# A change to a kernel

A Trainium2 kernel in Tile for eight cores. Each change is traced through the code before it is run; then its result is given, and at the end why.

## The inputs

From the reference program:

~~~python
D_MODEL = 1024
BATCH = 1
SEQ = 1024
DEPTH = 1
N_MIXERS = 2
FNET_GROUPS = 8
FNET_GROUP_DIM = D_MODEL // FNET_GROUPS
DIFF_HEADS = 8
DK = D_MODEL // (2 * DIFF_HEADS)
DV = 2 * DK
QK_WIDTH = DIFF_HEADS * 2 * DK
V_WIDTH = DIFF_HEADS * DV
Q_BLOCK = 128
ALIBI_MAX_BIAS = 8.0
D_FF = 2816
CONV_WIDTH = 3
LN_EPS = 1e-5
ALPHA = (2.0 * DEPTH) ** 0.25
BETA = (8.0 * DEPTH) ** -0.25
kernel_name = "hybrid_fnet_diffattn_encoder"
_drawn_inputs = setup_float32
def setup_float32(seed: int = 0) -> dict:
    key = jax.random.key(0)
    keys = iter(jax.random.split(key, 64))
    def nrm(shape, scale):
        return jax.random.normal(next(keys), shape, jnp.float32) * scale
    def gain(n):
        return 1.0 + nrm((n,), 0.02)
    d = {}
    d["x"] = nrm((BATCH, SEQ, D_MODEL), 1.0)
    d["c"] = nrm((BATCH, D_MODEL), 1.0)
    def ada(prefix):
        d[prefix + "ada_w"] = nrm((D_MODEL, 6 * D_MODEL), 0.5 * D_MODEL ** -0.5)
        d[prefix + "ada_b"] = nrm((6 * D_MODEL,), 0.01)
    def ln(name):
        d[name + "_g"] = gain(D_MODEL)
        d[name + "_b"] = nrm((D_MODEL,), 0.01)
    def ffn(prefix):
        d[prefix + "ffn_w_up"] = nrm((D_MODEL, 2 * D_FF), BETA * D_MODEL ** -0.5)
        d[prefix + "ffn_conv_w"] = nrm((CONV_WIDTH, 2 * D_FF), CONV_WIDTH ** -0.5)
        d[prefix + "ffn_conv_b"] = nrm((2 * D_FF,), 0.01)
        d[prefix + "ffn_w_down"] = nrm((D_FF, D_MODEL), BETA * D_FF ** -0.5)
    ada("l0_")
    d["l0_fnet_w_out"] = nrm((D_MODEL, D_MODEL), BETA * D_MODEL ** -0.5)
    ln("l0_ln_mix")
    ffn("l0_")
    ln("l0_ln_ffn")
    ada("l1_")
    w_qk = nrm((D_MODEL, 2 * QK_WIDTH), D_MODEL ** -0.5)
    w_v = nrm((D_MODEL, V_WIDTH), BETA * D_MODEL ** -0.5)
    d["l1_attn_w_in"] = jnp.concatenate([w_qk, w_v], axis=1)
    d["l1_attn_lambda_q1"] = nrm((DK,), 0.1)
    d["l1_attn_lambda_k1"] = nrm((DK,), 0.1)
    d["l1_attn_lambda_q2"] = nrm((DK,), 0.1)
    d["l1_attn_lambda_k2"] = nrm((DK,), 0.1)
    d["l1_attn_subln_g"] = gain(DV)
    d["l1_attn_w_out"] = nrm((V_WIDTH, D_MODEL), BETA * V_WIDTH ** -0.5)
    ln("l1_ln_mix")
    ffn("l1_")
    ln("l1_ln_ffn")
    return d
def setup_float32(seed=0):
    import zlib
    import numpy as np
    out = dict(_drawn_inputs(seed))
    spreads = {}
    factors = {'l0_ada_b': 8.0,
     'l0_ln_mix_g': 7.338,
     'l0_ln_mix_b': 14.852,
     'l0_ffn_conv_b': 64.0,
     'l0_ln_ffn_g': 8.004,
     'l0_ln_ffn_b': 16.336,
     'l0_ffn_w_up': 3.813,
     'l0_ffn_conv_w': 3.782,
     'l0_ffn_w_down': 3.751}
    for name, (base, spread) in spreads.items():
        noise = np.random.default_rng([zlib.crc32(name.encode()), seed]).standard_normal(out[name].shape)
        drawn = base * np.exp(spread * noise) if base else spread * noise
        out[name] = __import__('jax').numpy.asarray(drawn.astype(out[name].dtype))
    for name, factor in factors.items():
        out[name] = (out[name] * factor).astype(out[name].dtype)
    return out
def setup_inputs():
    return {k: jnp.asarray(v).astype(jnp.bfloat16) for k, v in setup_float32(0).items()}
~~~

## The kernel

This version passes the check below. Lines that stand in the diff are not repeated here, as marked.

~~~python
import math
import numpy as np
# ... lines 3 to 8 stand in the diff
OP = mybir.AluOpType
MESH = ("core_a", "core_b", "hbm")
G8 = [list(range(8))]
D = 1024
FF = 2816
FS = FF // 8
CH = [(0, 128), (128, 128), (256, 96)]
# ... lines 16 to 29 stand in the diff
    ch = np.concatenate([np.cos(a2) * norm, -np.sin(a2) * norm, np.sin(a2) * norm, np.eye(128)], axis=1)
    bf = ml_dtypes.bfloat16
# ... lines 32 to 238 stand in the diff
~~~

## The check

Each version is built for the chip and then run in the instruction-level simulator with its race detector on. The run must end, and the outputs must be finite and agree with the reference within bounds. A version can fail by a data race, a semaphore race, a deadlock, NaN or inf, wrong values, a read of memory that it has not written, or a refusal by the build. The simulator fills memory that was never written with NaN and refuses most reads of bytes that still belong to an earlier tile. Tile gives a tile its slot at its first write; tiles of one tag take their slots in the order in which the code first writes them, while other ready work may be reordered; a deadlock over slots is found when the kernel is built.

## Change 1, to the kernel above

~~~diff
--- before.py
+++ after.py
@@ -3,6 +3,12 @@
 import ml_dtypes
 import concourse.bass as bass
 from concourse import mybir
+from concourse.libnrt import (
+    TRN2_NUM_CORES_PER_NODE,
+    PhysicalAddress,
+    get_dma_mask_from_physical,
+    logical_to_physical_core_id,
+)
 BF = mybir.dt.bfloat16
 F32 = mybir.dt.float32
 AF = mybir.ActivationFunctionType
@@ -16,14 +22,18 @@
 EPS = 1e-5
 ALPHA = 2.0 ** 0.25
 def input_shard_spec():
-    return {"x": (None, MESH, None)}
-def _dft_tables():
-    s = np.arange(512)[:, None]
-    k = np.arange(513)[None, :]
-    ang = 2 * np.pi * ((s * k) % 1024) / 1024
-    c, sn = np.cos(ang), np.sin(ang)
-    seq = np.concatenate([c[:, 0:513:2], c[:, 1:512:2], sn[:, 0:512:2], sn[:, 1:512:2]], axis=1)
-    seq = seq.reshape(4, 128, 1025).transpose(1, 0, 2)
+    return {"x": (None, MESH, None), "l0_ada_b": (None,)}
+def _tables():
+    s = np.arange(256)[:, None]
+    m = np.arange(128)[None, :]
+    ang = lambda k: 2 * np.pi * ((s * k) % 1024) / 1024
+    blocks = []
+    for r in (1, 3, 0, 2):
+        c, sn = np.cos(ang(4 * m + r)), np.sin(ang(4 * m + r))
+        if r == 0:
+            sn[:, 0] = np.cos(ang(np.array([[512]])))[:, 0]
+        blocks += [c, sn]
+    seq = np.stack(blocks, axis=1).reshape(2, 128, 8, 128).transpose(1, 0, 2, 3)
     d = np.arange(128)
     a2 = 2 * np.pi * ((d[:, None] * d[None, :]) % 128) / 128
     norm = 1.0 / math.sqrt(1024 * 128)
@@ -32,207 +42,401 @@
     return np.ascontiguousarray(seq).astype(bf), ch.astype(bf)
 def kernel(tc, ins, outs):
     nc = tc.nc
-    seq_np, ch_np = _dft_tables()
+    seq_np, ch_np = _tables()
     seq_d = nc.inline_tensor(seq_np, name="dft_seq")
     ch_d = nc.inline_tensor(ch_np, name="dft_ch")
+    NOSYNC = mybir.DependencyInfo(mybir.DependencyClass.NoSync, mybir.DependencyReason.DATA)
+    SYNC = mybir.DependencyInfo(mybir.DependencyClass.Sync, mybir.DependencyReason.DATA)
+    ET = mybir.EngineType
     with tc.sbuf_pool(name="sb", bufs=1) as p, tc.psum_pool(name="ps", bufs=1) as pp:
         T = lambda shape, dt, name, tag=None: p.tile(shape, dt, name=name, tag=tag or name)
-        x = T([128, D], BF, "x")
-        nc.sync.dma_start(out=x[:], in_=ins["x"][0])
-        seq = T([128, 4, 1025], BF, "seq")
-        nc.sync.dma_start(out=seq[:], in_=seq_d[:, :, :])
-        cT = T([128, 8], BF, "cT")
-        nc.scalar.dma_start(out=cT[:], in_=ins["c"][0].rearrange("(k p) -> p k", p=128))
-        chm = T([128, 512], BF, "chm")
-        nc.scalar.dma_start(out=chm[:], in_=ch_d[:, :])
-        cd, nsd, psd, ident = (chm[:, i * 128:(i + 1) * 128] for i in range(4))
-        pid = nc.sync.partition_id()
-        ada = ins["l0_ada_w"].rearrange("(k p) n -> p k n", p=128)
-        adb = ins["l0_ada_b"]
-        a1 = T([128, 8, 2, 128], BF, "a1")
-        b1 = T([128, 2], BF, "b1")
-        a2 = T([128, 8, 512], BF, "a2")
-        b2 = T([128, 4], BF, "b2")
-        for j in range(2):
-            nc.sync.dma_start(out=a1[:, :, j, :], in_=ada[:, :, bass.ds(pid * 128 + j * 1024, 128)])
-            nc.sync.dma_start(out=b1[:, j:j + 1], in_=adb[bass.ds(pid * 128 + j * 1024, 128)].rearrange("(p o) -> p o", o=1))
-        nc.sync.dma_start(out=a2[:], in_=ada[:, :, bass.ds(pid * 512 + 2048, 512)])
-        nc.sync.dma_start(out=b2[:], in_=adb[bass.ds(pid * 512 + 2048, 512)].rearrange("(q p) -> p q", p=128))
-        wo = T([128, 8, D], BF, "wo")
-        for h in range(2):
-            nc.sync.dma_start(out=wo[:, 4 * h:4 * h + 4], in_=ins["l0_fnet_w_out"].rearrange("(g p) n -> p g n", p=128)[:, 4 * h:4 * h + 4])
-        gm = {}
-        for nm in ("l0_ln_mix_g", "l0_ln_mix_b", "l0_ln_ffn_g", "l0_ln_ffn_b"):
-            gm[nm] = T([128, D], BF, nm)
-            nc.sync.dma_start(out=gm[nm][:], in_=ins[nm][None, :].to_broadcast([128, D]))
-        cw = T([128, 2, 3, 4], BF, "cw")
-        nc.vector.memset(cw[:], 0.0)
-        for hf in range(2):
+        P = lambda shape, bank, name, dt=F32: pp.tile(shape, dt, name=name, tag=name, offset=bank * 2048)
+        last = [None]
+        after = [None]
+        def load(out, in_):
+            i = nc.sync.dma_start(out=out, in_=in_).ins
+            if last[0] is not None:
+                tc.add_manual_dep(i, last[0].name, NOSYNC, reason="load order")
+            if after[0] is not None:
+                tc.add_manual_dep(i, after[0].name, SYNC, reason="load start")
+                after[0] = None
+            last[0] = i
+            return i
+        hx = T([128, 8, 128], BF, "hx")
+        fr = T([128, 8, 128], BF, "fr")
+        ma = [T([128, 8, 3], F32, f"ma{i}") for i in range(2)]
+        hall = [T([128, 2, 8, 4, 64], BF, f"hall{a}") for a in range(2)]
+        gr = [T([128, 8, 128], BF, f"gr{t}") for t in range(3)]
+        al = T([128, 2, 8, 512], BF, "al")
+        def main(cc):
+            sems = iter(cc.sems)
+            def send(out, src, pattern, kind):
+                s = next(sems)
+                inc = cc.remote_dma_broadcast_einops(out, src, remote_sem=s, **{kind: pattern})
+                return lambda: cc.wait_inc(s, inc, acquire=[out])
+            A2A = ("R p S f -> S p R f", "rearrange")
+            AG = ("R p f -> S p R f", "repeat")
+            x = T([128, D], BF, "x")
+            for h in range(2):
+                load(x[:, h * 512:(h + 1) * 512], ins["x"][0, :, h * 512:(h + 1) * 512])
+            c8 = T([8, 128], BF, "c8")
+            nc.scalar.dma_start(out=c8[:], in_=ins["c"][0].rearrange("(k p) -> k p", p=128))
+            chm = T([128, 512], BF, "chm")
+            nc.scalar.dma_start(out=chm[:], in_=ch_d[:, :])
+            cd, ident = chm[:, 0:128], chm[:, 384:512]
+            pid = nc.sync.partition_id()
+            vpid = nc.vector.partition_id()
+            ada = ins["l0_ada_w"].rearrange("(k p) n -> p k n", p=128)
+            adb = ins["l0_ada_b"]
+            aw = [T([128, 8, 384], BF, f"aw{i}") for i in range(2)]
+            ab = [T([128, 3], BF, f"ab{i}") for i in range(2)]
+            def load_ada(i):
+                for h in range(2):
+                    load(aw[i][:, 4 * h:4 * h + 4], ada[:, 4 * h:4 * h + 4, bass.ds(pid * 384 + i * 3072, 384)])
+                load(ab[i][:], adb[bass.ds(pid * 384 + i * 3072, 384)].rearrange("(q p) -> p q", p=128))
+            load_ada(0)
+            dz = T([128, 512], BF, "dz")
+            nc.vector.memset(dz[:], 0.0)
+            eps_t = T([128, 2], F32, "eps_t")
+            nc.vector.memset(eps_t[:, 0:1], EPS)
+            nc.vector.memset(eps_t[:, 1:2], EPS / (ALPHA * ALPHA))
+            warm = T([128, 2], F32, "warm")
+            nc.scalar.activation(out=warm[:, 0:1], in_=eps_t[:, 0:1], func=AF.Sqrt)
+            def spin(n, bank, rhs=None):
+                t = P([128, 512], bank, f"spin{len(spins)}")
+                spins.append(t)
+                for _ in range(n):
+                    nc.tensor.matmul(t[:], dz[:, 0:128], dz[:] if rhs is None else rhs, start=True, stop=True)
+            spins = []
+            spin(10, 7)
+            st = T([128, 2, 6], F32, "st0")
+            for h in range(2):
+                nc.vector.bn_stats(out=st[:, h, :], in_=x[:, h * 512:(h + 1) * 512])
+            mv0 = T([128, 2], F32, "mv0")
+            rs0 = T([128, 1], F32, "rs0")
+            nc.vector.bn_aggr(out=mv0[:], in_=st[:])
+            nc.scalar.activation(out=rs0[:], in_=mv0[:, 1:2], func=AF.Sqrt, bias=eps_t[:, 0:1])
+            nc.vector.reciprocal(out=rs0[:], in_=rs0[:])
+            hn = T([128, D], BF, "hn")
+            hn_i = nc.vector.tensor_scalar(out=hn[:], in0=x[:], scalar1=mv0[:, 0:1], scalar2=rs0[:], op0=OP.subtract, op1=OP.mult).ins
+            wait_hx = send(hx[:], hn[:].rearrange("p (s f) -> p s f", s=8), *A2A)
+            cps = P([128, 8], 6, "cps", BF)
+            nc.tensor.transpose(cps[:], c8[:], chm[0:8, 384:392])
+            ct = T([128, 8], BF, "ct")
+            e8 = T([128, 8], F32, "e8")
+            ex = T([128, 8], F32, "ex")
+            n8 = T([128, 8], F32, "n8")
+            cs = T([128, 8], BF, "cs")
+            nc.scalar.copy(out=ct[:], in_=cps[:])
+            nc.scalar.activation(out=n8[:], in_=cps[:], func=AF.Copy, scale=-1.0)
+            nc.gpsimd.memset(e8[:], math.e)
+            nc.gpsimd.tensor_tensor(out=ex[:], in0=e8[:], in1=n8[:], op=OP.pow)
+            nc.vector.tensor_scalar(out=ex[:], in0=ex[:], scalar1=1.0, scalar2=None, op0=OP.add)
+            nc.vector.reciprocal(out=ex[:], in_=ex[:])
+            nc.vector.tensor_tensor(out=cs[:], in0=ex[:], in1=ct[:], op=OP.mult)
+            identf = T([128, 128], F32, "identf")
+            swapf = T([128, 128], F32, "swapf")
+            nc.scalar.copy(out=identf[:], in_=ident)
+            nc.scalar.copy(out=swapf[:, 0:64], in_=chm[:, 448:512])
+            nc.scalar.copy(out=swapf[:, 64:128], in_=chm[:, 384:448])
+            seq = T([128, 2, 8, 128], BF, "seq")
+            after[0] = hn_i
+            load(seq[:, :, 0:4], seq_d[:, :, 0:4])
+            load(seq[:, :, 4:8], seq_d[:, :, 4:8])
+            wo = T([128, 8, D], BF, "wo")
+            wod = ins["l0_fnet_w_out"].rearrange("(g p) n -> p g n", p=128)
+            def load_wo(a, b):
+                for g in range(a, b):
+                    load(wo[:, g], wod[:, g])
+            load_wo(0, 1)
+            def ada_vectors(i, bank):
+                mps = P([128, 3], bank, f"mps{i}")
+                for q in range(3):
+                    for k in range(8):
+                        nc.tensor.matmul(mps[:, q:q + 1], aw[i][:, k, q * 128:(q + 1) * 128], cs[:, k:k + 1], start=(k == 0), stop=(k == 7))
+                mo = T([128, 3], F32, f"mo{i}")
+                mo_i = nc.vector.tensor_tensor(out=mo[:], in0=mps[:], in1=ab[i][:], op=OP.add).ins
+                return ma[i][:].rearrange("p r q -> p (r q)"), send(ma[i][:], mo[:], *AG), mo_i
+            ma1, wait_ma1, mo_i = ada_vectors(0, 7)
+            after[0] = mo_i
+            load_wo(1, 6)
+            spin(4, 6)
+            wait_hx()
+            he = T([128, 4, 128], BF, "he")
+            ho = T([128, 4, 128], BF, "ho")
+            nb = T([128, 2, 128], BF, "nb")
+            hee = T([128, 2, 128], BF, "hee")
+            heo = T([128, 2, 128], BF, "heo")
+            nc.vector.tensor_tensor(out=ho[:], in0=hx[:, 0:4], in1=hx[:, 4:8], op=OP.subtract)
+            nc.vector.tensor_tensor(out=nb[:], in0=hx[:, 6:8], in1=hx[:, 2:4], op=OP.subtract)
+            nc.vector.tensor_tensor(out=he[:], in0=hx[:, 0:4], in1=hx[:, 4:8], op=OP.add)
+            nc.vector.tensor_tensor(out=hee[:], in0=he[:, 0:2], in1=he[:, 2:4], op=OP.add)
+            nc.vector.tensor_tensor(out=heo[:], in0=he[:, 0:2], in1=he[:, 2:4], op=OP.subtract)
+            a_, b_ = ho[:, 0:2], ho[:, 2:4]
+            Pt = T([128, 514], BF, "Pt")
+            Qt = T([128, 514], BF, "Qt")
+            nc.gpsimd.memset(Qt[:, 0:514:512], 0.0)
+            C1, S1, C3, S3, C0, S0, C2, S2 = range(8)
+            plans = [
+                ("po", 0, [[(a_, C1), (nb, S1)], [(a_, C3), (b_, S3)]]),
+                ("qo", 1, [[(a_, S1), (b_, C1)], [(a_, S3), (nb, C3)]]),
+                ("pe", 2, [[(hee, C0)], [(heo, C2)]]),
+                ("qe", 3, [[(hee, S0)], [(heo, S2)]]),
+            ]
+            sc1 = T([128, 1], F32, "sc1")
+            shv = T([128, 1], BF, "shv")
+            chs = T([128, 384], BF, "chs")
+            for nm, bank, groups in plans:
+                ps = P([128, 2, 128], bank, nm)
+                for q, terms in enumerate(groups):
+                    mm = [(src, tb, i) for src, tb in terms for i in range(2)]
+                    for n, (src, tb, i) in enumerate(mm):
+                        nc.tensor.matmul(ps[:, q, :], src[:, i, :], seq[:, i, tb, :], start=(n == 0), stop=(n == len(mm) - 1))
+                t4 = lambda t: t[:, 0:512].rearrange("p (m q) -> p q m", q=4)
+                if nm == "po":
+                    nc.scalar.copy(out=t4(Pt)[:, 1::2, :], in_=ps[:])
+                    wait_ma1()
+                    nc.vector.tensor_scalar(out=sc1[:], in0=ma1[:, bass.ds(vpid + 8, 1)], scalar1=1.0, scalar2=None, op0=OP.add)
+                    nc.vector.tensor_scalar(out=shv[:], in0=ma1[:, bass.ds(vpid, 1)], scalar1=1024.0, scalar2=None, op0=OP.mult)
+                    nc.vector.tensor_scalar(out=chs[:], in0=chm[:, 0:384], scalar1=sc1[:], scalar2=None, op0=OP.mult)
+                elif nm == "qo":
+                    nc.vector.tensor_copy(out=t4(Qt)[:, 1::2, :], in_=ps[:])
+                elif nm == "pe":
+                    nc.scalar.copy(out=t4(Pt)[:, 0::2, :], in_=ps[:])
+                else:
+                    nc.vector.tensor_copy(out=Pt[:, 512:513], in_=ps[:, 0, 0:1])
+                    nc.vector.tensor_copy(out=Qt[:, 4:512:4], in_=ps[:, 0, 1:128])
+                    nc.vector.tensor_copy(out=Qt[:, 2:512:4], in_=ps[:, 1, :])
+            fT = T([128, D], BF, "fT")
+            lo = P([128, 512], 4, "lo")
+            hi = P([128, 512], 5, "hi")
+            nc.tensor.matmul(lo[:], chs[:, 0:128], Pt[:, 0:512], start=True, stop=False)
+            nc.tensor.matmul(lo[:, 0:1], cd, shv[:], start=False, stop=False)
+            nc.tensor.matmul(lo[:], chs[:, 128:256], Qt[:, 0:512], start=False, stop=True)
+            nc.scalar.copy(out=fT[:, 0:512], in_=lo[:])
+            nc.tensor.matmul(hi[:], chs[:, 0:128], Pt[:, 512:0:-1], start=True, stop=False)
+            nc.tensor.matmul(hi[:], chs[:, 256:384], Qt[:, 512:0:-1], start=False, stop=True)
+            ft_i = nc.vector.tensor_copy(out=fT[:, 512:1024], in_=hi[:]).ins
+            wait_fr = send(fr[:], fT[:].rearrange("p (s f) -> p s f", s=8), *A2A)
+            def gate_rows(i, col, bank):
+                gc = T([128, 8], BF, f"gc{i}")
+                nc.vector.tensor_scalar(out=gc[:], in0=col, scalar1=1.0 / ALPHA, scalar2=None, op0=OP.mult)
+                g = T([128, 512], BF, f"gb{i}")
+                ps = P([128, 512], bank, f"gps{i}")
+                for c in range(4):
+                    for h in range(2):
+                        k = 4 * h + c
+                        nc.tensor.matmul(ps[h * 64:h * 64 + 64, c * 128:(c + 1) * 128], gc[:, k:k + 1].to_broadcast([128, 64]), ident, start=True, stop=True)
+                nc.scalar.copy(out=g[:], in_=ps[:])
+                return g
+            g1b = gate_rows(0, ma1[:, 16:24], 6)
+            spin(6, 0)
+            xh = T([128, 2, 512], BF, "xh")
+            gm = {nm: T([128, 512], BF, nm) for nm in ("mix_g", "mix_b", "ffn_g", "ffn_b")}
+            def load_gm(nm):
+                for h in range(2):
+                    load(gm[nm][h * 64:h * 64 + 64, :], ins["l0_ln_" + nm][None, h * 512:(h + 1) * 512].to_broadcast([64, 512]))
+            after[0] = ft_i
+            load_wo(6, 8)
+            for h in range(2):
+                load(xh[h * 64:h * 64 + 64], ins["x"][0].rearrange("(a q) d -> q a d", q=64)[:, :, h * 512:(h + 1) * 512])
+            load_ada(1)
+            load_gm("mix_g")
+            load_gm("mix_b")
+            cv = T([4, 2, FS], BF, "cv")
+            load(cv[0:3], ins["l0_ffn_conv_w"].rearrange("w (h f) -> w h f", h=2)[:, :, bass.ds(pid * FS, FS)])
+            load(cv[3:4], ins["l0_ffn_conv_b"][None, :].rearrange("w (h f) -> w h f", h=2)[:, :, bass.ds(pid * FS, FS)])
+            wu = T([128, 8, 2, FS], BF, "wu")
+            wud = ins["l0_ffn_w_up"].rearrange("(k p) (h n) -> p k h n", p=128, h=2)
+            KO = [0, 4, 1, 5, 2, 6, 3, 7]
+            def load_wu(ks):
+                for k in ks:
+                    load(wu[:, k], wud[:, k, :, bass.ds(pid * FS, FS)])
+            load_wu(KO[:4])
+            def norm(t, bank, src, which):
+                s6 = T([128, 6], F32, "s6" + t)
+                sp = P([128, 2, 6], bank, "sp" + t)
+                mv = T([128, 2], F32, "mv" + t)
+                rs = T([128, 1], F32, "rs" + t)
+                nc.vector.bn_stats(out=s6[:], in_=src)
+                nc.tensor.matmul(sp[:, 0, :], identf[:], s6[:], start=True, stop=True)
+                nc.tensor.matmul(sp[:, 1, :], swapf[:], s6[:], start=True, stop=True)
+                yield
+                nc.vector.bn_aggr(out=mv[:], in_=sp[:])
+                nc.scalar.activation(out=rs[:], in_=mv[:, 1:2], func=AF.Sqrt, bias=eps_t[:, which:which + 1])
+                yield
+                nc.vector.reciprocal(out=rs[:], in_=rs[:])
+                n = T([128, 512], BF, "n" + t)
+                nc.vector.tensor_scalar(out=n[:], in0=src, scalar1=mv[:, 0:1], scalar2=rs[:], op0=OP.subtract, op1=OP.mult)
+                yield n
+            def residual(t, bank, ps, base, gate, g, b, out, hot):
+                z = T([128, 512], BF, "z" + t)
+                nc.vector.tensor_tensor(out=z[:], in0=ps[:], in1=gate[:], op=OP.mult)
+                yield
+                nc.vector.tensor_tensor(out=z[:], in0=z[:], in1=base, op=OP.add)
+                if hot is not None:
+                    spin(2, hot, z[:])
+                yield
+                for n in norm(t, bank, z[:], 1):
+                    yield
+                if hot is not None:
+                    spin(2, hot, n[:])
+                nc.vector.tensor_tensor(out=n[:], in0=n[:], in1=gm[g][:], op=OP.mult)
+                yield
+                nc.vector.tensor_tensor(out=out, in0=n[:], in1=gm[b][:], op=OP.add)
+                if hot is not None:
+                    spin(2, hot, out)
+                yield
+            def staggered(chains, lag):
+                live = [[c, i * lag] for i, c in enumerate(chains)]
+                while live:
+                    for e in list(live):
+                        if e[1] > 0:
+                            e[1] -= 1
+                        elif next(e[0], StopIteration) is StopIteration:
+                            live.remove(e)
+            wait_fr()
+            yp = [P([128, 512], 4 + a, f"yp{a}") for a in range(2)]
+            for a in range(2):
+                for g in range(8):
+                    for h in range(2):
+                        nc.tensor.matmul(yp[a][h * 64:h * 64 + 64, :], fr[:, g, a * 64:a * 64 + 64], wo[:, g, h * 512:(h + 1) * 512], start=(g == 0), stop=(g == 7))
+            cwp = P([128, 2, 3, 4], 2, "cwp", BF)
+            for hf in range(2):
+                for t, (o, n) in enumerate(CH):
+                    nc.tensor.transpose(cwp[0:n, hf, t, :], cv[:, hf, o:o + n], chm[0:4, 384:388])
+            ma2, wait_ma2, _ = ada_vectors(1, 1)
+            sc2 = T([128, 8], F32, "sc2")
+            cwf = T([128, 2, 3, 4], F32, "cwf")
+            h2 = [T([128, 8, 64], BF, f"h2{a}") for a in range(2)]
+            x1 = [T([128, 512], BF, f"x1{a}") for a in range(2)]
+            wait_h = [[None, None], [None, None]]
+            h2_i = [None, None]
+            def front(a):
+                yield from residual(f"a{a}", 6, yp[a], xh[:, a, :], g1b, "mix_g", "mix_b", x1[a][:], 0)
+                for n in norm(f"x{a}", 6, x1[a][:], 0):
+                    yield
+                tp = [P([128, 2, 128], (7, 3 + a)[e], f"tp{a}{e}", BF) for e in range(2)]
+                for c in range(4):
+                    nc.tensor.transpose(tp[c % 2][:, c // 2, :], n[:, c * 128:(c + 1) * 128], ident)
+                if a == 0:
+                    wait_ma2()
+                    nc.vector.tensor_scalar(out=sc2[:], in0=ma2[:, 8:16], scalar1=1.0, scalar2=None, op0=OP.add)
+                for c in range(4):
+                    for h in range(2):
+                        k = c + 4 * h
+                        src, dst = tp[c % 2][:, c // 2, h * 64:h * 64 + 64], h2[a][:, 2 * c + h, :]
+                        if c % 2:
+                            i = nc.scalar.activation(out=dst, in_=src, func=AF.Identity, scale=sc2[:, k:k + 1], bias=ma2[:, k:k + 1])
+                        else:
+                            i = nc.vector.tensor_scalar(out=dst, in0=src, scalar1=sc2[:, k:k + 1], scalar2=ma2[:, k:k + 1], op0=OP.mult, op1=OP.add)
+                h2_i[a] = i.ins
+                for j in range(2):
+                    wait_h[a][j] = send(hall[a][:, j].rearrange("p r c q -> p r (c q)"), h2[a][:, 4 * j:4 * j + 4].rearrange("p c q -> p (c q)"), *AG)
+                yield
+            staggered([front(0), front(1)], 3)
+            nc.scalar.copy(out=cwf[:], in_=cwp[:])
+            nc.scalar.activation(out=warm[:, 1:2], in_=eps_t[:, 0:1], func=AF.Gelu)
+            after[0] = h2_i[0]
+            load_wu(KO[4:])
+            after[0] = h2_i[1]
+            wd = T([128, 3, 8, D], BF, "wd")
+            wds = ins["l0_ffn_w_down"].rearrange("(r f) n -> f r n", r=8)
             for t, (o, n) in enumerate(CH):
-                nc.sync.dma_start(out=cw[0:n, hf, t, 0:3], in_=ins["l0_ffn_conv_w"][:, bass.ds(pid * FS + hf * FF + o, n)].rearrange("w p -> p w"))
-                nc.sync.dma_start(out=cw[0:n, hf, t, 3:4], in_=ins["l0_ffn_conv_b"][bass.ds(pid * FS + hf * FF + o, n)].rearrange("(p o) -> p o", o=1))
-        wu = T([128, 8, 2, FS], BF, "wu")
-        for hf in range(2):
-            nc.sync.dma_start(out=wu[:, :, hf, :], in_=ins["l0_ffn_w_up"].rearrange("(k p) n -> p k n", p=128)[:, :, bass.ds(pid * FS + hf * FF, FS)])
-        wd = T([128, 3, 8, D], BF, "wd")
-        wds = ins["l0_ffn_w_down"].rearrange("(r f) n -> f r n", r=8)
-        for t, (o, n) in enumerate(CH):
+                for r in range(0, 8, 2):
+                    load(wd[0:n, t, r:r + 2], wds[o:o + n, r:r + 2])
+            load_gm("ffn_g")
+            load_gm("ffn_b")
+            g2b = None
+            wait_g = []
+            for t, (o, n) in enumerate(CH):
+                us = {hf: P([128, 8, 2, 64], (4 * t + 2 * (1 - hf)) % 8, f"u{t}{hf}") for hf in (1, 0)}
+                def up(hf, h, a, k, first, final):
+                    j, i = (k % 4) // 2, (k % 2) * 2 + k // 4
+                    nc.tensor.matmul(us[hf][0:n, 4 * h:4 * h + 4, a, :], wu[:, k, hf, o:o + n], hall[a][:, j, 4 * h:4 * h + 4, i, :], start=first, stop=final)
+                if t == 0:
+                    for a in range(2):
+                        for j in range(2):
+                            wait_h[a][j]()
+                            for k in KO[4 * j:4 * j + 4]:
+                                for hf in (1, 0):
+                                    for h in range(2):
+                                        up(hf, h, a, k, a == 0 and k == 0, a == 1 and k == 7)
+                else:
+                    for hf in (1, 0):
+                        for k in KO:
+                            for a in range(2):
+                                for h in range(2):
+                                    up(hf, h, a, k, a == 0 and k == 0, a == 1 and k == 7)
+                if t == 0:
+                    g2b = gate_rows(1, ma2[:, 16:24], 6)
+                vv = {}
+                for hf in (1, 0):
+                    u = us[hf][:].rearrange("p r a q -> p (r a q)")
+                    w = lambda i: cwf[0:n, hf, t, i:i + 1]
+                    f = T([128, D], F32, f"f{t}{hf}", tag=f"f{hf}")
+                    v = T([128, D], BF, f"v{t}{hf}", tag=f"v{t % 2}{hf}")
+                    nc.scalar.activation(out=f[0:n], in_=u[0:n], func=AF.Identity, scale=w(1), bias=w(3))
+                    nc.vector.scalar_tensor_tensor(out=f[0:n, 1:D], in0=u[0:n, 0:D - 1], scalar=w(0), in1=f[0:n, 1:D], op0=OP.mult, op1=OP.add)
+                    nc.vector.scalar_tensor_tensor(out=v[0:n, 0:D - 1], in0=u[0:n, 1:D], scalar=w(2), in1=f[0:n, 0:D - 1], op0=OP.mult, op1=OP.add)
+                    nc.vector.tensor_copy(out=v[0:n, D - 1:D], in_=f[0:n, D - 1:D])
+                    vv[hf] = v
+                    if hf:
+                        gl = T([128, D], BF, f"gl{t}", tag=f"gl{t % 2}")
+                        nc.scalar.activation(out=gl[0:n], in_=v[0:n], func=AF.Gelu)
+                ga = T([128, D], BF, f"ga{t}")
+                nc.vector.tensor_tensor(out=ga[0:n], in0=gl[0:n], in1=vv[0][0:n], op=OP.mult)
+                wait_g.append(send(gr[t][0:n], ga[0:n].rearrange("p (s f) -> p s f", s=8), *A2A))
+            nc.scalar.activation(out=warm[:, 0:1], in_=eps_t[:, 0:1], func=AF.Sqrt)
+            nc.gpsimd.memset(al[:], 0.0)
+            y2 = [P([128, 512], 4 + a, f"y2{a}") for a in range(2)]
+            def down(a, t):
+                n = CH[t][1]
+                for r in range(8):
+                    for h in range(2):
+                        nc.tensor.matmul(y2[a][h * 64:h * 64 + 64, :], gr[t][0:n, r, a * 64:a * 64 + 64], wd[0:n, t, r, h * 512:(h + 1) * 512], start=(t == 0 and r == 0), stop=(t == 2 and r == 7))
+            wait_g[0]()
+            wait_g[1]()
+            for a, t in ((0, 0), (0, 1), (1, 0)):
+                down(a, t)
+            wait_g[2]()
+            for a, t in ((0, 2), (1, 1), (1, 2)):
+                down(a, t)
+            fin = [T([128, 512], BF, f"fin{a}") for a in range(2)]
+            for a in range(2):
+                for _ in residual(f"b{a}", 6, y2[a], x1[a][:], g2b, "ffn_g", "ffn_b", fin[a][:], None):
+                    pass
+            return fin
+        shared = [hx, fr, *ma, *hall, *gr]
+        with tc.manual_schedule(engines={ET.PE, ET.DVE, ET.Activation}):
+            with tc.collective(replica_groups=G8, shared_outs=[s[:] for s in shared], sems=11) as cc:
+                fin = main(cc)
+        NODE = TRN2_NUM_CORES_PER_NODE
+        with tc.collective(replica_groups=G8, shared_outs=[al[:]], sems=4) as cc:
+            for arm in tc.SwitchCoreId([ET.Pool], n=4 * NODE):
+                rank = arm.logical % 8
+                base = arm.logical % NODE - rank
+                phys = [logical_to_physical_core_id(base + r, arm.node_id_4, trn_type="TRN2") for r in range(8)]
+                assert phys[rank] == arm.pa.phys
+                mask = [get_dma_mask_from_physical(q, phys[0]) for q in phys]
+                if rank:
+                    pa = PhysicalAddress.from_phys(phys[0])
+                    for a in range(2):
+                        cc.remote_dma(al[:, a, rank, :], fin[a][:], remote_sem=cc.sems[2 * a + rank // 4], pid=pa.pnc, routing_id=pa.rid, dma_engine_mask=mask[rank])
+                else:
+                    cc.wait_entry_barrier(synchronizes=[])
+                    for a in range(2):
+                        for s in range(2):
+                            inc = sum(bin(mask[r]).count("1") for r in range(max(1, 4 * s), 4 * s + 4))
+                            cc.wait_inc(cc.sems[2 * a + s], inc, acquire=[al[:, a, 4 * s:4 * s + 4, :]])
+        ov = outs[0][0].rearrange("(r a q) d -> a q r d", a=2, q=64)
+        for a in range(2):
             for h in range(2):
-                nc.sync.dma_start(out=wd[0:n, t, 4 * h:4 * h + 4], in_=wds[o:o + n, 4 * h:4 * h + 4])
-        def bcast(name, out, src, pattern, kind):
-            with tc.collective(replica_groups=G8, shared_outs=[out], sems=1) as cc:
-                inc = cc.remote_dma_broadcast_einops(out, src, remote_sem=cc.sems[0], **{kind: pattern})
-                cc.wait_inc(cc.sems[0], inc, acquire=[out])
-        eps_t = T([128, 2], F32, "eps_t")
-        nc.vector.memset(eps_t[:, 0:1], EPS)
-        nc.vector.memset(eps_t[:, 1:2], EPS / (ALPHA * ALPHA))
-        cnt = [0]
-        def stats(src, which=0):
-            cnt[0] += 1
-            st = T([128, 2, 6], F32, f"st{cnt[0]}")
-            mv = T([128, 2], F32, f"mv{cnt[0]}")
-            rs = T([128, 1], F32, f"rs{cnt[0]}")
-            for i in range(2):
-                nc.vector.bn_stats(out=st[:, i, :], in_=src[:, i * 512:(i + 1) * 512])
-            nc.vector.bn_aggr(out=mv[:], in_=st[:])
-            nc.scalar.activation(out=rs[:], in_=mv[:, 1:2], func=AF.Sqrt, bias=eps_t[:, which:which + 1])
-            nc.vector.reciprocal(out=rs[:], in_=rs[:])
-            return mv[:, 0:1], rs[:]
-        mu, rs = stats(x)
-        hn = T([128, D], BF, "hn")
-        nc.vector.tensor_scalar(out=hn[:], in0=x[:], scalar1=mu, scalar2=rs, op0=OP.subtract, op1=OP.mult)
-        hx = T([128, 8, 128], BF, "hx")
-        bcast("a2a1", hx[:], hn[:].rearrange("p (s f) -> p s f", s=8), "R p S f -> S p R f", "rearrange")
-        cs = T([128, 8], F32, "cs")
-        csb = T([128, 8], BF, "csb")
-        nc.scalar.activation(out=cs[:], in_=cT[:], func=AF.Exp, scale=-1.0)
-        nc.vector.tensor_scalar(out=cs[:], in0=cs[:], scalar1=1.0, scalar2=None, op0=OP.add)
-        nc.vector.reciprocal(out=cs[:], in_=cs[:])
-        nc.vector.tensor_tensor(out=csb[:], in0=cs[:], in1=cT[:], op=OP.mult)
-        mps = pp.tile([128, 8], F32, name="mps", tag="q3")
-        for j in range(6):
-            for k in range(8):
-                w = a1[:, k, j, :] if j < 2 else a2[:, k, (j - 2) * 128:(j - 1) * 128]
-                nc.tensor.matmul(mps[:, j:j + 1], w, csb[:, k:k + 1], start=(k == 0), stop=(k == 7))
-        m1 = T([128, 2], F32, "m1")
-        m2 = T([128, 4], F32, "m2")
-        nc.vector.tensor_tensor(out=m1[:], in0=mps[:, 0:2], in1=b1[:], op=OP.add)
-        nc.vector.tensor_tensor(out=m2[:], in0=mps[:, 2:6], in1=b2[:], op=OP.add)
-        ma = T([128, 8, 4], F32, "ma")
-        bcast("agm", ma[:], m2[:], "R p f -> S p R f", "repeat")
-        sc1 = T([128, 1], F32, "sc1")
-        nc.vector.tensor_scalar(out=sc1[:], in0=m1[:, 1:2], scalar1=1.0, scalar2=None, op0=OP.add)
-        shv = T([128, 1], BF, "shv")
-        nc.vector.tensor_scalar(out=shv[:], in0=m1[:, 0:1], scalar1=1024.0, scalar2=None, op0=OP.mult)
-        chs = T([128, 384], BF, "chs")
-        nc.vector.tensor_scalar(out=chs[:], in0=chm[:, 0:384], scalar1=sc1[:], scalar2=None, op0=OP.mult)
-        he = T([128, 4, 128], BF, "he")
-        ho = T([128, 4, 128], BF, "ho")
-        nc.vector.tensor_tensor(out=he[:], in0=hx[:, 0:4], in1=hx[:, 4:8], op=OP.add)
-        nc.vector.tensor_tensor(out=ho[:], in0=hx[:, 0:4], in1=hx[:, 4:8], op=OP.subtract)
-        Pt = T([128, 514], BF, "Pt")
-        Qt = T([128, 514], BF, "Qt")
-        nc.vector.memset(Qt[:, 512:514], 0.0)
-        offs = [(he, 0, 257), (ho, 257, 256), (he, 513, 256), (ho, 769, 256)]
-        for i, (src, o, n) in enumerate(offs):
-            if i % 2 == 0:
-                dps = pp.tile([128, D], F32, name="dps", tag=f"q{i // 2}")
-            ps = dps[:, (i % 2) * 512:(i % 2) * 512 + 512]
-            for j in range(4):
-                nc.tensor.matmul(ps[:, 0:n], src[:, j, :], seq[:, j, o:o + n], start=(j == 0), stop=(j == 3))
-            dst = (Pt if i < 2 else Qt)
-            eng = nc.vector.tensor_copy if i % 2 else nc.scalar.copy
-            eng(out=dst[:, (i % 2):(i % 2) + 2 * n - 1:2], in_=ps[:, 0:n])
-        fT = T([128, D], BF, "fT")
-        lohi = pp.tile([128, D], F32, name="lohi", tag="q2")
-        lo, hi = lohi[:, 0:512], lohi[:, 512:D]
-        nc.tensor.matmul(lo, chs[:, 0:128], Pt[:, 0:512], start=True, stop=False)
-        nc.tensor.matmul(lo[:, 0:1], cd, shv[:], start=False, stop=False)
-        nc.tensor.matmul(lo, chs[:, 128:256], Qt[:, 0:512], start=False, stop=True)
-        nc.scalar.copy(out=fT[:, 0:512], in_=lo)
-        nc.tensor.matmul(hi, chs[:, 0:128], Pt[:, 512:0:-1], start=True, stop=False)
-        nc.tensor.matmul(hi, chs[:, 256:384], Qt[:, 512:0:-1], start=False, stop=True)
-        nc.vector.tensor_copy(out=fT[:, 512:1024], in_=hi)
-        fr = T([128, 8, 128], BF, "fr")
-        bcast("a2a2", fr[:], fT[:].rearrange("p (s f) -> p s f", s=8), "R p S f -> S p R f", "rearrange")
-        ones = T([128, 128], BF, "ones")
-        nc.vector.memset(ones[:], 1.0)
-        gb = []
-        for v in range(2):
-            dg = T([128, 8, 128], BF, f"dg{v}")
-            gcol = ma[:, 6 * v:6 * v + 2, :].rearrange("p r q -> p (r q)")
-            for c in range(8):
-                nc.gpsimd.tensor_scalar(out=dg[:, c, :], in0=ident, scalar1=ma[:, 6 * v + c // 4, c % 4:c % 4 + 1], scalar2=None, op0=OP.mult)
-            ps = pp.tile([128, D], F32, name="gps", tag="q3")
-            for h in range(2):
-                nc.tensor.matmul(ps[:, h * 512:(h + 1) * 512], ones[:], dg[:, 4 * h:4 * h + 4, :], start=True, stop=True)
-            g = T([128, D], BF, f"gb{v}")
-            nc.scalar.activation(out=g[:], in_=ps[:], func=AF.Copy, scale=1.0 / ALPHA)
-            gb.append(g)
-        sc2 = T([128, 8], F32, "sc2")
-        sh2 = ma[:, 2:4, :].rearrange("p r q -> p (r q)")
-        nc.vector.tensor_scalar(out=sc2[:], in0=ma[:, 4:6, :].rearrange("p r q -> p (r q)"), scalar1=1.0, scalar2=None, op0=OP.add)
-        def residual_ln(y, base, gate, g, b, out, tag):
-            z = T([128, D], F32, "z" + tag, tag="z")
-            nc.vector.tensor_tensor(out=z[:], in0=y[:], in1=gate[:], op=OP.mult)
-            nc.vector.tensor_tensor(out=z[:], in0=z[:], in1=base[:], op=OP.add)
-            mu, rs = stats(z, 1)
-            n = T([128, D], BF, "n" + tag)
-            nc.vector.tensor_scalar(out=n[:], in0=z[:], scalar1=mu, scalar2=rs, op0=OP.subtract, op1=OP.mult)
-            nc.vector.tensor_tensor(out=n[:], in0=n[:], in1=gm[g][:], op=OP.mult)
-            nc.vector.tensor_tensor(out=out[:], in0=n[:], in1=gm[b][:], op=OP.add)
-        yp = pp.tile([128, D], F32, name="yp", tag="q0")
-        for h in range(2):
-            for g in range(8):
-                nc.tensor.matmul(yp[:, h * 512:(h + 1) * 512], fr[:, g, :], wo[:, g, h * 512:(h + 1) * 512], start=(g == 0), stop=(g == 7))
-        x1 = T([128, D], BF, "x1")
-        residual_ln(yp, x, gb[0], "l0_ln_mix_g", "l0_ln_mix_b", x1, "a")
-        mu, rs = stats(x1)
-        xn = T([128, D], BF, "xn")
-        nc.vector.tensor_scalar(out=xn[:], in0=x1[:], scalar1=mu, scalar2=rs, op0=OP.subtract, op1=OP.mult)
-        tp = pp.tile([128, 8, 128], BF, name="tp", tag="q1")
-        h2 = T([128, 8, 128], BF, "h2")
-        for c in range(8):
-            nc.tensor.transpose(tp[:, c, :], xn[:, c * 128:(c + 1) * 128], ident)
-        for c in range(8):
-            if c % 2:
-                nc.scalar.activation(out=h2[:, c, :], in_=tp[:, c, :], func=AF.Identity, scale=sc2[:, c:c + 1], bias=ma[:, 2 + c // 4, c % 4:c % 4 + 1])
-            else:
-                nc.vector.tensor_scalar(out=h2[:, c, :], in0=tp[:, c, :], scalar1=sc2[:, c:c + 1], scalar2=ma[:, 2 + c // 4, c % 4:c % 4 + 1], op0=OP.mult, op1=OP.add)
-        hall = T([128, 8, 8, 128], BF, "hall")
-        bcast("agh", hall[:].rearrange("p r c q -> p r (c q)"), h2[:].rearrange("p c q -> p (c q)"), "R p f -> S p R f", "repeat")
-        cwf = T([128, 2, 3, 4], F32, "cwf")
-        nc.vector.tensor_copy(out=cwf[:], in_=cw[:])
-        gr = []
-        for t, (o, n) in enumerate(CH):
-            tt = []
-            for hf in (1, 0):
-                u = pp.tile([128, D], F32, name="u", tag=f"q{(2 * t + 1 - hf + 2) % 4}")
+                eng = (nc.sync, nc.scalar)[h]
+                hs, cs_ = slice(h * 64, h * 64 + 64), slice(h * 512, (h + 1) * 512)
+                eng.dma_start(out=ov[a][:, 0, cs_], in_=fin[a][hs])
+            for r0, r1 in ((1, 4), (4, 8)):
                 for h in range(2):
-                    for c in range(8):
-                        nc.tensor.matmul(u[0:n, h * 512:(h + 1) * 512], wu[:, c, hf, o:o + n], hall[:, 4 * h:4 * h + 4, c, :], start=(c == 0), stop=(c == 7))
-                w = lambda i: cwf[0:n, hf, t, i:i + 1]
-                v = T([128, D], F32, f"v{t}{hf}", tag=f"v{t % 2}{hf}")
-                nc.scalar.activation(out=v[0:n], in_=u[0:n], func=AF.Identity, scale=w(1), bias=w(3))
-                nc.vector.scalar_tensor_tensor(out=v[0:n, 1:D], in0=u[0:n, 0:D - 1], scalar=w(0), in1=v[0:n, 1:D], op0=OP.mult, op1=OP.add)
-                nc.vector.scalar_tensor_tensor(out=v[0:n, 0:D - 1], in0=u[0:n, 1:D], scalar=w(2), in1=v[0:n, 0:D - 1], op0=OP.mult, op1=OP.add)
-                tt.append(v)
-            gl = T([128, D], BF, f"gl{t}")
-            nc.scalar.activation(out=gl[0:n], in_=tt[0][0:n], func=AF.Gelu)
-            ga = T([128, D], BF, f"ga{t}")
-            nc.vector.tensor_tensor(out=ga[0:n], in0=gl[0:n], in1=tt[1][0:n], op=OP.mult)
-            r = T([128, 8, 128], BF, f"gr{t}")
-            bcast(f"a2a3{t}", r[0:n], ga[0:n].rearrange("p (s f) -> p s f", s=8), "R p S f -> S p R f", "rearrange")
-            gr.append(r)
-        y2 = pp.tile([128, D], F32, name="y2", tag="q0")
-        for h in range(2):
-            first = True
-            for t, (o, n) in enumerate(CH):
-                for r in range(8):
-                    nc.tensor.matmul(y2[:, h * 512:(h + 1) * 512], gr[t][0:n, r, :], wd[0:n, t, r, h * 512:(h + 1) * 512], start=first, stop=(t == 2 and r == 7))
-                    first = False
-        fin = T([128, D], BF, "fin")
-        residual_ln(y2, x1, gb[1], "l0_ln_ffn_g", "l0_ln_ffn_b", fin, "b")
-        al = T([128, 8, D], BF, "al", tag="wo")
-        bcast("agf", al[:], fin[:], "R p f -> S p R f", "repeat")
-        nc.sync.dma_start(out=outs[0][0].rearrange("(r p) d -> p r d", p=128), in_=al[:])
+                    eng = (nc.sync, nc.scalar)[h]
+                    hs, cs_ = slice(h * 64, h * 64 + 64), slice(h * 512, (h + 1) * 512)
+                    eng.dma_start(out=ov[a][:, r0:r1, cs_], in_=al[hs, a, r0:r1, :])
~~~

### Trace

1. Diff by hunk.
 - Imports: four `libnrt` names for physical core addresses.
 - Spec: `l0_ada_b` is declared unsharded.
 - Tables: `seq` becomes [128,2,8,128], eight cos/sin blocks for residues 1, 3, 0, 2.
 - Set-up: PSUM tiles get fixed banks through `offset=bank * 2048`, each with its own tag; loads on SP are chained; shared outputs are `hx, fr, ma, hall, gr`, with 11 semaphores.
 - Front: `cs`, `mps0` and `mps1` in banks 7 and 1, the transform in banks 0 to 3, `lo`/`hi` in 4 and 5.
 - Middle: 64-token halves `a`, feature halves on partition halves, `norm` tiles in bank 6, `cwp` in bank 2, `tp` in 7, 3, 4.
 - FFN: `us` in bank pairs; `cv`/`cwp`/`cwf` replace `cw` and its `nc.vector.memset(cw[:], 0.0)`.
 - End: a gather to rank 0 through `al`, then the output stores.

2. Transform algebra. For k=4m+1, cos(θ+π/2) = -sin θ, so P needs a·C1 - b·S1. `nb` is `hx[:, 6:8] - hx[:, 2:4]` = -b, and the plan has `(a_, C1), (nb, S1)`. For k=4m+3 the term is +b·S3, as planned. Q needs a·S1+b·C1 and a·S3-b·C3, also as planned. Even k fold to `hee` (4m) and `heo` (4m+2). Column 0 of S0 holds cos at k=512, and `Pt[:, 512:513]` takes it. The signs agree.

3. Is any of `Qt` unwritten when `Qt[:, 512:0:-1]` reads columns 512 to 1? `Qt[:, 0:514:512]` writes 0 and 512; `t4(Qt)[:, 1::2, :]` writes all odd columns; `Qt[:, 4:512:4]` writes 127 columns and `Qt[:, 2:512:4]` 128. Every column read is covered. `Pt` gets odd, even and 512.

4. Modulation columns. Core r computes columns r·384+q·128, so flat index 3r+q is feature block 3r+q. With `vpid + 8` the scale block is read, 16 to 23 are the gates. The second half starts at 3072, so 0:8 is shift2 and 8:16 scale2. The indices hold.

5. Semaphores: sends are hx, ma0, fr, ma1, four for `hall`, three for `gr`, which is 11; `sems=11`. `next(sems)` does not run out.

6. Bank 6 under `staggered([front(0), front(1)], 3)`: does one chain write its `sp` tile before the other has read its own? Chain 0 performs step s in round s; chain 1 performs it in round s+3. `sp` is written in steps 3 and 8 and read in 4 and 9. Chain 0: rounds 3-4 and 8-9. Chain 1: 6-7 and 11-12. These intervals are disjoint. `tp` for a=0 is written and read in round 11, for a=1 in round 14. Bank 4 is free for `tp11` because `yp[0]` was read in round 1.

7. Accumulation in `yp[a]`: the `start=(g == 0)` matmuls for h=0 and h=1 share a bank but write partitions 0-63 and 64-127. The Trainium skill's PSUM page states that the clear covers the bank on the quadrants written only, so neither erases the other. In `up`, only a=0, k=0 starts; the a=1 columns then have clear bits and are overwritten first. `KO` begins with 0 and ends with 7, so the flags fit.

8. FFN layout: `h2` index 2c+h, sent in j groups of four. For k=c+4h, `j=(k % 4) // 2` and `i=(k % 2) * 2 + k // 4`. For k=6: c=2, h=1, index 5, j=1, i=1; the formula gives j=1, i=0+1. It matches.

9. Conv weights. The removed block cleared `cw` before partial loads of `0:n`, then copied all of it. The new block is
 `cwp = P([128, 2, 3, 4], 2, "cwp", BF)` and
 `nc.tensor.transpose(cwp[0:n, hf, t, :], cv[:, hf, o:o + n], chm[0:4, 384:388])`.
 `cv` is complete: rows 0:3 from the weights, row 3 from the bias, so the four-row input is written. For t=0 and t=1, n=128 and all rows are written. For t=2, `CH` gives (256, 96): rows 0-95 only.

10. What reads it? `nc.scalar.copy(out=cwf[:], in_=cwp[:])` reads all 128 partitions of all 24 elements. Rows 96-127 at t=2 are bytes 16-23 (hf=0) and 40-47 (hf=1). Does anything write those under `cwp`? The six transposes are its only writers, there is no memset, and 96 rows are exactly three quadrants. Bank 2 previously held `pe`, `P([128, 2, 128], 2, ...)` in F32, 1024 bytes on all 128 partitions. So those bytes still hold `pe` data, from an earlier tile. The values would be harmless afterwards, since `w(i)` reads only `cwf[0:n, ...]`, but the read itself is of the kind that the simulator refuses. The copy is unconditional on every core.

11. Does anything fail before that copy? PSUM operands are read by DVE or ScalarE only; the GpSimd ops touch SBUF (`e8`, `ex`, `n8`, `Qt`, `al`). Transposes are BF to BF. Largest SBUF tiles in KiB: wd 48, wo 16, hall 16, al 16, aw 12, wu 11, f 8, v 8; with the rest about 200, under roughly 208. `cps` gets all 128 rows from an [8,128] input. `xh`, `gm` and `wo` are loaded whole before use.

12. Later places. `us` for t=0 takes banks 0-1 and 2-3, after `cwf` has been copied; t=1 takes 4-7 after `g2b` left bank 6; t=2 reuses 0-3. Conv operations use `0:n`. `al` is cleared before the gather; block 0 on rank 0 is not read back because `fin` supplies it. Other ranks store zeros from `al`; which core's output is compared is not shown. The physical-address calls cannot be checked from the printed lines.

13. Weighing. The one fault established is the copy of all of `cwp` when its 96-row third chunk leaves rows 96-127 to the earlier tile `pe`. It does not depend on the schedule and precedes the FFN. The forecast is a refused read of another tile's data. The remaining doubt is whether the simulator attributes those PSUM bytes to `pe` at that read.

Verdict before the run: it reads memory that it has not written, or goes out of bounds (chance of passing: 14 in 100).

### Result

The version read memory that it had not written, or went out of bounds.

~~~text
concourse.bass_interp.WorkerFailure: Worker process crashed during simulation: 1 (exit code 1), 4 (exit code 1), 5 (exit code 1), 7 (exit code 1), 8 (exit code 1)
Worker 1 raised RuntimeError: Attempt to read data for psum tensor cwp_369 (id: 15) accessed memory that's potentially conflicting with
- pe_265 (line 53, id: 7)
(The other workers' errors are in this exception's `raised`, and on stderr.)
~~~

## Trying a fix

Step 10 already found this fault: the read of `cwp_369` is its whole-tile copy, and `pe_265`, line 53 being the `P` lambda, is the earlier bank 2 tile that it names. A repair can bound each chunk's copy by `n`; the readers of `cwf` need no more.

~~~diff
--- before.py
+++ after.py
@@ -336,5 +336,6 @@
                 yield
             staggered([front(0), front(1)], 3)
-            nc.scalar.copy(out=cwf[:], in_=cwp[:])
+            for t, (o, n) in enumerate(CH):
+                nc.scalar.copy(out=cwf[0:n, :, t, :], in_=cwp[0:n, :, t, :])
             nc.scalar.activation(out=warm[:, 1:2], in_=eps_t[:, 0:1], func=AF.Gelu)
             after[0] = h2_i[0]
~~~

Each copy now reads exactly the rows that its two transposes wrote, and every use of `cwf` takes `0:n` of the same chunk. Two more ScalarE instructions add no tile and no semaphore, and they still precede the FFN matmuls into bank 2. The remaining risk is a fault that this one hid, mainly in the untried gather: the physical addresses, the counts from the DMA masks, and the zeros that other ranks store. Chance of passing: 72 in 100.

The patched version passed the check.

The run confirms the patch: the whole check passes, the address calls and mask counts of the gather included, though it was not run on a chip. It cures the fault, since the three copies read only bytes that the six transposes wrote. It adds no ordering that the data does not need; it gives up only the single copy, for three ScalarE instructions. Writing all of `cwp` before the transposes would be another way to make the whole-tile copy legal; it was not run.

## Why change 1 failed

The rule is the check's stated one: most reads of bytes that still belong to an earlier tile are refused, whether or not the values are used later. Stale rows count as soon as a copy names them.

The removed code had `nc.vector.memset(cw[:], 0.0)` before its partial loads, which made its whole-tile `tensor_copy` into `cwf` safe. The change kept the whole-tile copy and dropped the clear.

On a chip the stale values would only reach `cwf[96:128, :, 2, :]`. Every use takes `cwf[0:n, hf, t, i:i + 1]` with n=96 there, so by the code no output depends on them; only the checker objects.

The trace in hindsight. Steps 9 and 10 decided it, and both hold: the row coverage and the byte ranges recount correctly. Step 11's "with the rest about 200" was an estimate without a full sum; the simulation having started shows that the build found space. Step 12 left the physical-address calls and the compared output open; the patched version, which differs only in the `cwf` copy, passes, so both satisfy the check. The message settles step 13's doubt about attribution.

To carry over. For every read of a tile, in SBUF or PSUM, compare the partitions and bytes that it names with those that the tile's own writes cover; a shorter last chunk or a dropped clear is a common gap. The simulator refuses most reads of the uncovered bytes if an earlier tile held them, and they hold its NaN fill if nothing ever wrote them.
